# A change to a kernel

A Trainium2 kernel in raw Bass. Each change is traced through the code before it is run; then its result is given, and at the end why.

## The inputs

From the reference program:

~~~python
D_MODEL = 1024
BATCH = 1
SEQ = 512
DEPTH = 2
N_EVEN = (DEPTH + 1) // 2
N_ODD = DEPTH // 2
ALPHA = (2 * DEPTH) ** 0.25
BETA = (8 * DEPTH) ** -0.25
LN_EPS = 1e-5
SC_WIDTH = D_MODEL
SC_KERNEL = 3
SSM_INNER = D_MODEL
SSM_HEADDIM = 64
SSM_HEADS = SSM_INNER // SSM_HEADDIM
SSM_GROUPS = 2
SSM_STATE = 128
SSM_CONV = 4
SSM_CHUNK = 128
SSM_XBC = SSM_INNER + 2 * SSM_GROUPS * SSM_STATE
MIX0_IN = 3 * SC_WIDTH + SSM_INNER + SSM_XBC + SSM_HEADS
MIX0_OUT = SC_WIDTH + SSM_INNER
FOX_HEADS = 16
FOX_HEADDIM = D_MODEL // FOX_HEADS
FOX_WIDTH = FOX_HEADS * FOX_HEADDIM
FOX_IN = 3 * FOX_WIDTH + FOX_HEADS
FOX_BLOCK = 128
D_FF = 2816
FFN_KERNEL = 3
DEPTH_2 = 1
HEAD_DIM = 64
DIFF_HEADS = 8
DIFF_VDIM = 2 * HEAD_DIM
NSA_HEADS = 16
NSA_GROUPS = 4
NSA_HPG = NSA_HEADS // NSA_GROUPS
CMP_BLOCK = 32
CMP_STRIDE = 16
CMP_HIDDEN = 256
SEL_BLOCK = 64
SEL_TOP = 16
WINDOW = 512
FORCED_SCORE = 1e4
D_FF_2 = 4 * D_MODEL
ROPE_THETA = 10000.0
EPS = 1e-6
Q_BLOCK = 128
def setup_inputs(seed=0):
    out = dict(first_inputs(seed))
    for name, value in second_inputs(seed + 1).items():
        if name != "x":
            out[name + "_2"] = value
    return out
def setup_inputs(seed=0):
    import zlib
    import numpy as np
    out = dict(_drawn_inputs(seed))
    spreads = {}
    factors = {'ssm_conv_b': 5.913,
     'ssm_d': 2.97,
     'ssm_norm_g': 8.0,
     'ffn_conv_b': 8.0,
     'ln_mix_g_2': 3.545,
     'diff_q_norm_g_2': 6.493,
     'diff_k_norm_g_2': 6.451,
     'diff_lambda_q1_2': 7.604,
     'diff_lambda_k1_2': 6.443,
     'diff_lambda_q2_2': 3.028,
     'diff_subln_g_2': 7.355,
     'nsa_q_norm_g_2': 8.0,
     'nsa_k_norm_g_2': 8.0,
     'cmp_pos_k_2': 8.0,
     'cmp_pos_v_2': 3.751,
     'ln_mlp_g_2': 3.297}
    for name, (base, spread) in spreads.items():
        noise = np.random.default_rng([zlib.crc32(name.encode()), seed]).standard_normal(out[name].shape)
        drawn = base * np.exp(spread * noise) if base else spread * noise
        out[name] = __import__('jax').numpy.asarray(drawn.astype(out[name].dtype))
    for name, factor in factors.items():
        out[name] = (out[name] * factor).astype(out[name].dtype)
    return out
~~~

## The kernel

This version passes the check below. Parts that the changes do not touch are left out, as marked.

~~~python
import math
from collections import namedtuple
from contextlib import ExitStack
import numpy as np
import concourse.bass as bass
from concourse import mybir
F32, F32R, BF16 = mybir.dt.float32, mybir.dt.float32r, mybir.dt.bfloat16
ALU = mybir.AluOpType
ACT = mybir.ActivationFunctionType
AX = mybir.AxisListType.X
P = 128
SEQ, DM = 512, 1024
NC_ = SEQ // P
KT = DM // P
DEPTH = 2
ALPHA = (2 * DEPTH) ** 0.25
# ... lines 17 to 21 left out
FT = DFF // P
# ... lines 23 to 31 left out
def build(nc, A, out):
# ... lines 33 to 35 left out
    def place(name, shape, dt=F32, at=None):
        size = int(np.prod(shape[1:])) * (2 if dt == BF16 else 4)
        if at is None:
# ... lines 39 to 43 left out
    def sems(prefix, names):
        return namedtuple(prefix, names)(*[sem(f"{prefix}_{n}") for n in names.split()])
    def shared(prefix, names):
        return (namedtuple(prefix, names + " at"), namedtuple(prefix + "_at", names),
                {n: sem(f"{prefix}_{n}") for n in names.split()}, {n: 0 for n in names.split()})
# ... lines 49 to 55 left out
    WH = place("WH", [P, 2, 1024], F32R)
    WL = place("WL", [P, 2, 1024], F32R)
    X = place("X", [P, KT, SEQ])
# ... lines 59 to 91 left out
        return place(name, shape, dt, at=arena + int(kb * 1024))
    PS = ctx.enter_context(nc.psum_tensor("PS", [P, 8, 512], F32))
# ... lines 94 to 101 left out
    def hi(act, b, U, i, u):
        slot = u % 2
        act.wait_ge(raw_loaded[slot], 16 * ((b + u) // 2 + 2) + 8 * U * i)
        act.wait_ge(unit_done, b + u + 1 + U * i)
        act.activation(WH[:, slot, :], RAW[:, slot, :], ACT.Copy).then_inc(hi_ready, 1)
    def lo(dve, b, U, i, u):
        slot = u % 2
        dve.wait_ge(hi_ready, b + u + 3 + U * i)
        dve.tensor_tensor(WL[:, slot, :], RAW[:, slot, :], WH[:, slot, :], ALU.subtract).then_inc(lo_ready, 1)
    def mm3(pe, o, wh, wl, ah, al, first, last, rhs_is_weight=False):
        if rhs_is_weight:
            pe.matmul(o, ah, wh, start=first, stop=False)
            pe.matmul(o, al, wh, start=False, stop=False)
            return pe.matmul(o, ah, wl, start=False, stop=last)
        pe.matmul(o, wh, ah, start=first, stop=False)
        pe.matmul(o, wh, al, start=False, stop=False)
        return pe.matmul(o, wl, ah, start=False, stop=last)
    def at_start(i, u):
        return isinstance(i, int) and i == 0 and u == 0
    def unit_fm(pe, b, U, i, u, o, ah, al, tile_ready=None):
        slot = u % 2
        pe.wait_ge(lo_ready, b + u + 1 + U * i)
        for k in range(KT):
            if tile_ready is not None and at_start(i, u):
                tile_ready(k)
            last = mm3(pe, o, WH[:, slot, k * P:(k + 1) * P], WL[:, slot, k * P:(k + 1) * P],
                       ah[:, k, :], al(k) if callable(al) else al[:, k, :], k == 0, k == KT - 1)
        last.then_inc(unit_done, 1)
    early_s = shared("early", "half hi lo")
    ex, e0, e1, em = (turn(early_s, half=2, hi=2, lo=2) for _ in range(4))
    def early_hi(act, b, s):
        for u in range(2):
            act.wait_ge(raw_loaded[u], 16 * ((b + u) // 2 + 2))
            act.wait_ge(s.half, s.at.half + u + 1)
            act.activation(WH[:, u, 0:512], RAW[:, u, 0:512], ACT.Copy).then_inc(s.hi, 1)
    def rest_hi(act, b, u):
        act.wait_ge(unit_done, b + u + 1)
        act.activation(WH[:, u, 512:1024], RAW[:, u, 512:1024], ACT.Copy).then_inc(hi_ready, 1)
    def early_lo(dve, b, s):
        for u in range(2):
            dve.wait_ge(s.hi, s.at.hi + u + 1)
            dve.tensor_tensor(WL[:, u, 0:512], RAW[:, u, 0:512], WH[:, u, 0:512], ALU.subtract).then_inc(s.lo, 1)
    def rest_lo(dve, b, u):
        dve.wait_ge(hi_ready, b + u + 3)
        dve.tensor_tensor(WL[:, u, 512:1024], RAW[:, u, 512:1024], WH[:, u, 512:1024], ALU.subtract).then_inc(lo_ready, 1)
    def unit_halves(pe, b, u, o, ah, al, s):
        for k in range(KT):
            if k == 0:
                pe.wait_ge(s.lo, s.at.lo + u + 1)
            if k == 4:
                pe.wait_ge(lo_ready, b + u + 3)
            last = mm3(pe, o, WH[:, u, k * P:(k + 1) * P], WL[:, u, k * P:(k + 1) * P], ah[:, k, :],
                       al(k) if callable(al) else al[:, k, :], k == 0, k == KT - 1)
        last.then_inc(unit_done, 1)
    def unit_pair(pe, b, banks, tile_ready, ah=XH, al=XL, early=None):
        for k in range(KT):
            tile_ready(k)
            for u in range(2):
                if k == 0:
                    pe.wait_ge(lo_ready, b + u + 1)
                last = mm3(pe, banks[u], WH[:, u, k * P:(k + 1) * P], WL[:, u, k * P:(k + 1) * P],
                           ah[:, k, :], al(k) if callable(al) else al[:, k, :], k == 0, k == KT - 1)
                if k == 3 and early is not None:
# ... lines 165 to 167 left out
    def unit_tm(pe, b, U, i, u, banks, k0, before=None, tile_ready=None):
        slot = u % 2
        pe.wait_ge(lo_ready, b + u + 1 + U * i)
        for k in range(2):
            w = slice(k * 512, (k + 1) * 512)
            if tile_ready is not None:
                tile_ready(k0 + k)
            for c in range(NC_):
                if k0 + k == 0 and before is not None:
                    before(c)
                last = mm3(pe, banks(c), WH[:, slot, w], WL[:, slot, w],
# ... lines 179 to 256 left out
    def barrier(e, key, wait=True):
# ... lines 258 to 349 left out
    def setup_act(act):
        act.wait_ge(su.zero, 1)
        act.activation(NM[:, 0:1], EPS[:, 0:1], ACT.Copy)
        def tile(f):
            if f % 2:
                act.wait_ge(su.tr, f + 1)
                act.activation(XH[:, f, :], PS[:, 2 + f % 6, :], ACT.Copy).then_inc(su.hi, 1)
                act.activation(X[:, f, :], PS[:, 2 + f % 6, :], ACT.Copy).then_inc(su.eva, 1)
            else:
                act.wait_ge(su.evd, f // 2 + 1)
                act.activation(XH[:, f, :], X[:, f, :], ACT.Copy).then_inc(su.hi, 1)
        tile(0)
        tile(1)
        for u in range(2):
            act.wait_ge(raw_loaded[u], 16)
            act.wait_ge((su.r0, su.r1)[u], 16)
            act.activation(WH[:, u, :], RAW[:, u, :], ACT.Copy).then_inc(hi_ready, 1)
        for f in range(2, KT):
            tile(f)
        narrow_split_act(act)
    def setup_dve(dve):
        def out_of_psum(f):
            dve.wait_ge(su.tr, f + 1)
            dve.tensor_copy(X[:, f, :], PS[:, 2 + f % 6, :]).then_inc(su.evd, 1)
        def low(f):
            dve.wait_ge(su.hi, f + 1)
            if f % 2:
                dve.wait_ge(su.eva, f // 2 + 1)
            dve.tensor_tensor(XL[:, f, :], X[:, f, :], XH[:, f, :], ALU.subtract).then_inc(su.xl, 1)
        out_of_psum(0)
        out_of_psum(2)
        low(0)
        for u in range(2):
            dve.wait_ge(hi_ready, u + 1)
            dve.tensor_tensor(WL[:, u, :], RAW[:, u, :], WH[:, u, :], ALU.subtract).then_inc(lo_ready, 1)
        for f in range(1, KT):
            if f in (4, 6):
                out_of_psum(f)
            low(f)
        narrow_split_dve(dve)
    def params_pe(pe):
        pe.wait_ge(su.par, 16 * len(PARAM_ROWS))
        for g in range(5):
            last = pe.transpose(PS[:, 6 + g // 4, (g % 4) * P:(g % 4) * P + ROWS_OF[g]], PROW[0:ROWS_OF[g], g, :],
                                IDF[0:ROWS_OF[g], 0:ROWS_OF[g]])
        last.then_inc(su.tr, 1)
    def params_dve(dve):
        dve.wait_ge(su.tr, KT + 1)
        for g in range(5):
            dve.tensor_copy(PCOL[:, COL_OF[g]:COL_OF[g] + ROWS_OF[g]],
                            PS[:, 6 + g // 4, (g % 4) * P:(g % 4) * P + ROWS_OF[g]])
        dve.drain()
    def narrow_split_act(act):
        act.wait_ge(su.small, 48)
        act.activation(SW[0][0][:, :, :], SWR[:, :, 0:32], ACT.Copy).then_inc(su.sw, 1)
        act.activation(SW[1][0][:, :, :], SWR[:, :, 32:80], ACT.Copy).then_inc(su.sw, 1)
    def narrow_split_dve(dve):
        dve.wait_ge(su.sw, 2)
        dve.tensor_tensor(SW[0][1][:, :, :], SWR[:, :, 0:32], SW[0][0][:, :, :], ALU.subtract).then_inc(su.sw, 1)
        dve.tensor_tensor(SW[1][1][:, :, :], SWR[:, :, 32:80], SW[1][0][:, :, :], ALU.subtract).then_inc(su.sw, 1)
    YH = a_("YH", 0, [P, 16, SEQ], F32R)
    YL = a_("YL", 32, [P, 16, SEQ], F32R)
    XSF = a_("XSF", 64, [P, KT, SEQ])
    BF = a_("BF", 80, [P, 2, SEQ])
    CF = a_("CF", 84, [P, 2, SEQ])
    XP = a_("XP", 96, [P, 4, SEQ + 8])
    XQ = a_("XQ", 104.25, [P, 4, SEQ])
    ACST = a_("ACST", 116.25, [HEADS, SEQ])
    LT = a_("LT", 104, [P, 7, SEQ])
    SQ = (0, 1, 5, 6)
    norm_s = shared("norm", "res sum ev mean cent sq ssq var std dg bc tmp px hi xl")
    def norm_turn(xl=KT):
        return turn(norm_s, res=KT, sum=1, ev=2, mean=1, cent=KT, sq=KT, ssq=4, var=1, std=1, dg=1, bc=1, tmp=KT,
                    px=KT, hi=KT if xl else 0, xl=xl)
    def rms_turn(cent):
        return turn(norm_s, ev=1, cent=cent, sq=KT, ssq=4, var=1, std=1, dg=1, bc=1, tmp=KT, hi=KT, xl=KT)
    def normed(pe, s):
        return lambda k: pe.wait_ge(s.xl, s.at.xl + k + 1)
    FOLD = 1.0 / (64 * DM)
    def fold_pe(pe, bank, tile, ready, done, n=2):
        w = P // n
        for j in range(KT // n):
            ready(j)
            for hh in range(n):
                last = pe.matmul(PS[w * hh:w * hh + w, bank, :], ONES[:, 0:w], tile(n * j + hh), start=j == 0,
                                 stop=j == KT // n - 1)
            done(j, last)
# ... lines 437 to 447 stand in the diff
    def ssq_pe(pe, s, nth=1, bufs=SQ):
        fold_pe(pe, 0, lambda m: LT[:, bufs[m % len(bufs)], :], lambda j: pe.wait_ge(s.sq, s.at.sq + 2 * j + 2),
                lambda j, last: last.then_inc(s.ssq, 1))
        pe.wait_ge(s.ev, s.at.ev + nth)
        for c in range(NC_):
            last = pe.matmul(PS[:, 6, c:c + 1], LT[:, 2, c * P:(c + 1) * P], ONES[:, 0:1], start=True, stop=True)
        last.then_inc(s.var, 1)
        fill_pe(pe, 5)
        pe.wait_ge(s.dg, s.at.dg + 1)
        pe.matmul(PS[:, 7, :], ONES[:, :], LT[:, 4, :], start=True, stop=True).then_inc(s.bc, 1)
        fill_pe(pe, 8)
    def evac_act(act, s, bank, nth, scale=FOLD):
        act.activation(LT[:, 2, :], PS[:, bank, :], ACT.Copy, scale=scale).then_inc(s.ev, 1)
    def square_act(act, s, ready, nth, eps, bufs=SQ):
        n = len(bufs)
        for m in range(KT):
            ready(m)
            if m >= n:
                act.wait_ge(s.ssq, s.at.ssq + (m - n) // 2 + 1)
            act.activation(LT[:, bufs[m % n], :], X[:, m, :], ACT.Square).then_inc(s.sq, 1)
        act.wait_ge(s.ssq, s.at.ssq + 4)
        evac_act(act, s, 0, nth)
        act.wait_ge(s.var, s.at.var + 1)
# ... lines 471 to 480 stand in the diff
                act.wait_ge(s.tmp, s.at.tmp + m + 1)
                act.activation(XH[:, m, :], LT[:, SQ[m % 4], :], ACT.Identity, bias=PCOL[:, b + m:b + m + 1],
                               scale=PCOL[:, g + m:g + m + 1]).then_inc(s.hi, 1)
    def rstd_dve(dve, s):
        dve.wait_ge(s.std, s.at.std + 1)
        dve.reciprocal(LT[:, 3, 4:4 + NC_], LT[:, 3, 0:NC_])
        dve.drain()
# ... lines 488 to 498 stand in the diff
        dve.wait_ge(s.mean, s.at.mean + 1)
        for m in range(KT):
            dve.tensor_tensor(X[:, m, :], X[:, m, :], PS[:, 1, :], ALU.subtract).then_inc(s.cent, 1)
        rstd_dve(dve, s)
        for m in range(KT + 2):
            if m < KT:
                if m >= 4:
                    dve.wait_ge(s.px, s.at.px + m - 3)
                    if split:
                        dve.wait_ge(s.hi, s.at.hi + m - 3)
                dve.tensor_tensor(LT[:, SQ[m % 4], :], X[:, m, :], PS[:, 7, :], ALU.mult).then_inc(s.tmp, 1)
            if split and m >= 2:
                k = m - 2
                dve.wait_ge(s.px, s.at.px + k + 1)
                dve.wait_ge(s.hi, s.at.hi + k + 1)
                dve.tensor_tensor(XL[:, k, :], X[:, k, :], XH[:, k, :], ALU.subtract).then_inc(s.xl, 1)
    def ln_pool(pool, s, g, b):
        for m in range(KT):
            pool.wait_ge(s.tmp, s.at.tmp + m + 1)
            pool.tensor_scalar(X[:, m, :], LT[:, SQ[m % 4], :], PCOL[:, g + m:g + m + 1], PCOL[:, b + m:b + m + 1],
                               ALU.mult, ALU.add).then_inc(s.px, 1)
    def rms_act(act, s, g, ready, bufs=SQ):
        square_act(act, s, ready, 1, 1, bufs)
        for m in range(KT):
            act.wait_ge(s.tmp, s.at.tmp + m + 1)
            act.activation(XH[:, m, :], LT[:, SQ[m % 4], :], ACT.Copy, scale=PCOL[:, g + m:g + m + 1]).then_inc(s.hi, 1)
    def rms_dve(dve, s, g, bank_ready=None, after_res=None):
        if bank_ready is not None:
            for m in range(KT):
                bank_ready(dve, m)
                dve.tensor_tensor(X[:, m, :], X[:, m, :], PS[:, m, :], ALU.add).then_inc(s.cent, 1)
            after_res(dve)
        rstd_dve(dve, s)
        for m in range(KT + 2):
            if m < KT:
                dve.tensor_tensor(LT[:, SQ[m % 4], :], X[:, m, :], PS[:, 7, :], ALU.mult).then_inc(s.tmp, 1)
                dve.drain()
            if m >= 2:
                k = m - 2
                dve.wait_ge(s.hi, s.at.hi + k + 1)
                dve.scalar_tensor_tensor(out=XL[:, k, :], in0=LT[:, SQ[k % 4], :], scalar=PCOL[:, g + k:g + k + 1],
                                         in1=XH[:, k, :], op0=ALU.mult, op1=ALU.subtract).then_inc(s.xl, 1)
    tail_s = shared("tail", "bank")
    def tail_of(name):
        return (name, turn(tail_s, bank=6))
    def bank_ready(tail):
        name, s = tail
        def wait(e, m):
            if m % 4 == 3:
                e.wait_ge(unit_done, first[name] + size[name][0] * size[name][1] - (m == 3))
            else:
                e.wait_ge(s.bank, s.at.bank + m // 4 * 3 + m % 4 + 1)
        return wait
    def split_tail(fn, e, name):
        def body(i):
            for u in range(2):
                if not (isinstance(i, int) and 2 * i + u == 2 * size[name][1] - 1):
                    ring_step(fn, e, name, i, u)
# ... lines 557 to 565 stand in the diff
                slot = u % 2
                pe.wait_ge(lo_ready, first[name] + u + 1 + 2 * i)
                for k in range(2):
                    if arrives is not None:
                        arrives(u, 2 * i + k)
                    for m in range(4):
                        w = slice(k * 512 + m * P, k * 512 + (m + 1) * P)
# ... lines 573 to 579 stand in the diff
            if behind is not None and at_start(i, 0):
                pe.wait_ge(stage_end, 4 * passed["pe"])
        loop(pe, name, body, peel=1 if arrives is None else n - 1, peel_last=True)
    def split_only(fn, e, name):
        def body(i):
            for u in range(size[name][0]):
                ring_step(fn, e, name, i, u)
        loop(e, name, body)
    FH = a_("FH", 0, [P, FT, SEQ], F32R)
    FL = a_("FL", 44, [P, FT, SEQ], F32R)
    UP = a_("UP", 88, [P, 4, SEQ + 8])
    UT = a_("UT", 97, [P, 4, SEQ])
    FY = a_("FY", 105, [P, 2, SEQ])
    ffn_s = shared("ffn", "copied conv silu y hi")
    def ffn_turn():
        return turn(ffn_s, copied=4 + 2 * FT, conv=4 + 2 * FT, silu=2 + FT, y=FT, hi=2 + FT)
    def ffn_up_pe(pe, l, s, tile_ready, es):
        name = f"up{l}"
        def body(i):
            if at_start(i, 0):
                unit_pair(pe, first[name], (PS[:, 0, :], PS[:, 1, :]), tile_ready, early=es)
                for u in range(2):
                    pe.wait_ge(s.copied, s.at.copied + u + 3)
                    unit_halves(pe, first[name], u, PS[:, 2 + u, :], XH, XL, es)
                return
            for u in range(4):
                if not at_start(i, 0):
                    pe.wait_ge(s.copied, s.at.copied + 4 * i + u + 1)
                unit_fm(pe, first[name], 4, i, u, PS[:, u, :], XH, XL)
        loop(pe, name, body, peel=1)
    def ffn_up_act(act, l, s):
        name = f"up{l}"
        act.drain().then_inc(s.copied, 4)
        act.drain().then_inc(s.silu, 2)
        act.drain().then_inc(s.hi, 2)
        def body(i):
            for u in range(4):
                if isinstance(i, int) and u < 2:
                    rest_hi(act, first[name], u)
                else:
                    ring_step(hi, act, name, i, u)
                act.wait_ge(s.conv, s.at.conv + 4 * i + u + 1)
                act.activation(UP[:, u, 2:2 + SEQ], PS[:, u, :], ACT.Copy).then_inc(s.copied, 1)
                if u % 2:
                    jj = u // 2
                    act.wait_ge(s.conv, s.at.conv + 4 * i + u + 5)
                    act.activation(UT[:, u, :], UT[:, u, :], ACT.Silu).then_inc(s.silu, 1)
                    act.wait_ge(s.y, s.at.y + 2 * i + jj + 1)
                    act.activation(FH[:, ds(2 * i + jj, 1), :], FY[:, jj:jj + 1, :], ACT.Copy).then_inc(s.hi, 1)
        loop(act, name, body, peel=1)
    def ffn_up_dve(dve, l, s):
        name = f"up{l}"
        dve.memset(UP[:, :, 0:2], 0.0)
        dve.drain().then_inc(s.conv, 4)
        def body(i):
            for u in range(4):
                if isinstance(i, int) and u < 2:
                    rest_lo(dve, first[name], u)
                else:
                    ring_step(lo, dve, name, i, u)
                jj = u // 2
                j = 2 * i + jj
                col = C_FW + l * 132 + (u % 2) * FT + j
                dve.wait_ge(s.copied, s.at.copied + 4 * i + u + 5)
                tap = [PCOL[:, ds(col + 44 * t, 1)] for t in range(3)]
                bias = PCOL[:, ds(C_FB + l * 44 + (u % 2) * FT + j, 1)]
                dve.tensor_scalar(UT[:, u, :], UP[:, u, 0:SEQ], tap[0], bias, ALU.mult, ALU.add)
                dve.drain()
                dve.scalar_tensor_tensor(out=UT[:, u, :], in0=UP[:, u, 1:1 + SEQ], scalar=tap[1],
                                         in1=UT[:, u, :], op0=ALU.mult, op1=ALU.add)
                dve.drain()
                dve.scalar_tensor_tensor(out=UT[:, u, :], in0=UP[:, u, 2:2 + SEQ], scalar=tap[2],
                                         in1=UT[:, u, :], op0=ALU.mult, op1=ALU.add).then_inc(s.conv, 1)
                if u % 2:
# ... lines 654 to 656 left out
                    dve.tensor_tensor(FL[:, ds(j, 1), :], FY[:, jj:jj + 1, :], FH[:, ds(j, 1), :], ALU.subtract)
# ... lines 658 to 680 left out
    def narrow_fm_pe(pe, s, bank, sw, c0, c1):
        for k in range(KT):
            last = mm3(pe, PS[0:c1 - c0, bank, :], sw[0][:, k, c0:c1], sw[1][:, k, c0:c1], XH[:, k, :], XL[:, k, :],
                       k == 0, k == KT - 1)
        last.then_inc(s.fm, 1)
    def narrow_turn_pe(pe, s, bank, n, buf):
        pe.wait_ge(s.copied, s.at.copied + 1)
        for c in range(NC_):
            last = pe.transpose(PS[:, bank + 1, c * n:(c + 1) * n], buf[0:n, c * P:(c + 1) * P], IDF[0:n, 0:n])
        return last
    def narrow_pe(pe, s, bank, sw, c0, c1, buf):
        narrow_fm_pe(pe, s, bank, sw, c0, c1)
        return narrow_turn_pe(pe, s, bank, c1 - c0, buf)
    def narrow_dve(dve, s, bank, n, buf):
        dve.wait_ge(s.fm, s.at.fm + 1)
        dve.tensor_copy(buf[0:n, :], PS[0:n, bank, :]).then_inc(s.copied, 1)
# ... lines 697 to 770 left out
    def xbc_dve(dve):
# ... lines 772 to 774 left out
        for n in range(12):
            if n < 2:
                rest_lo(dve, first["xbc"], n)
            else:
                lo(dve, first["xbc"], 4, n // 4, n % 4)
# ... lines 780 to 837 left out
    ga = sems("ga", "copied ch y hi lo")
    zg = sems("zg", "silu u")
    gn = [turn(norm_s, ev=1, sq=4, ssq=2, var=1, std=1, dg=1, bc=1, tmp=4, hi=4, xl=4) for _ in range(GROUPS)]
    def mixer_unit_pe(pe, n):
# ... lines 842 to 855 left out
        else:
            half, i = divmod(n - N_GATE - N_Z, 4)
            if i == 0 and half == 0:
                pe.wait_ge(ga.hi, KT)
                pe.wait_ge(ga.lo, KT)
# ... lines 861 to 863 left out
            slot = i % 2
            pe.wait_ge(lo_ready, first["out0a"] + 4 * half + i + 1)
            for k in range(2):
                for m in range(4):
                    w = slice(k * 512 + m * P, k * 512 + (m + 1) * P)
                    last = mm3(pe, PS[:, 4 * half + m, :], WH[:, slot, w], WL[:, slot, w], YH[:, 2 * i + k, :],
# ... lines 870 to 1059 left out
    def mixer_dve(dve):
        dve.memset(CHP[:, 0:2], 0.0)
        dve.wait_ge(sd.exps, 1)
        for n in range(N_GATE + N_Z + N_OUT):
            z = n - N_GATE
            if n and n % 3 == 0 and n <= N_GATE:
                j = n // 3 - 1
                dve.wait_ge(ga.hi, j + 1)
                dve.tensor_tensor(YL[:, j, :], CY[:, :], YH[:, j, :], ALU.subtract).then_inc(ga.lo, 1)
# ... lines 1069 to 1118 left out
            mixer_stream(lo, dve, n)
# ... lines 1120 to 1143 left out
    def tm_pe(pe, name, s, behind=None, tile_ready=None, ahead_of=None):
        for q in range(size[name][1]):
            def free(c):
                if q >= 2 or behind == "tm":
                    pe.wait_ge(s.left, s.at.left + 4 * (q - 2) + c + 1)
                elif q == 0 and behind == "fm":
                    pe.wait_ge(s.left, s.at.left)
            for u in range(4):
                if ahead_of is not None:
# ... lines 1153 to 1159 left out
    def tm_act(act, name, s, dst, beside=None):
        for q in range(size[name][1]):
            for u in range(4):
                ring_step(hi, act, name, q, u)
                if beside is not None:
# ... lines 1165 to 1167 left out
    def foxqk_pe(pe):
        name, s = "foxqk", fq
        def body(i):
            if at_start(i, 0):
# ... lines 1172 to 1178 left out
            if at_start(i, 0):
# ... lines 1180 to 1192 left out
        chunk, at = PTAT[b]
# ... lines 1194 to 1200 left out
    def pair_scores_pe(pe, s, t, sub, query, key, bias=None):
# ... lines 1202 to 1207 left out
        for qb, c0 in SUBS[sub]:
            n = (qb + 1) * P
            if bias is not None:
# ... lines 1211 to 1231 left out
        for hh, b, at in CHUNKS[chunk]:
# ... lines 1233 to 1245 left out
    def pair_pe(pe, s, n, Px, PTx, query, key, value, bias=None, first_values=None, per_out=1, begun=0, first_turn=None):
        for t in range(n + 2):
# ... lines 1248 to 1251 left out
            if t >= 2:
# ... lines 1253 to 1256 left out
                if k % per_out == 0 and first_values is not None:
                    first_values(pe, o)
                pair_values_pe(pe, s, k, k % per_out == 0 and first_values is None, PTx, value)
            if t == 1 and first_turn is not None:
# ... lines 1261 to 1346 left out
    def pair_pool(pool, s, n, Px, gate=None):
        for t in range(n):
            for sub in range(3):
                pool.wait_ge(s.rw, s.at.rw + 3 * t + sub + 1)
                for qb, _ in SUBS[sub]:
                    for hh in range(2):
                        col = 8 * (t % 2) + NMCOL[qb] + hh
                        p = Px[:, t % 2, hh, POFF[qb]:POFF[qb] + (qb + 1) * P]
                        pool.tensor_scalar(p, p, RW[:, col:col + 1], 1.0 if gate is None else gate(t, hh, qb),
# ... lines 1356 to 1393 left out
    def foxqk_stage_dve(dve):
        def body(i):
            for u in range(2):
                ring_step(lo, dve, "foxqk", i, u)
# ... lines 1398 to 1439 left out
    def foxv_stage_dve(dve):
# ... lines 1441 to 1455 left out
        for n in range(8):
            ring_step(lo, dve, "foxv", n // 4, n % 4)
# ... lines 1458 to 1543 left out
    def dleft_of(e, bank, body):
        e.wait_ge(ld.left, ld.at.left + 4 * body + bank + 1)
    def dturn_pe(pe, tiles, bank):
        for k in tiles:
            src, f = (TQ, k) if k < KT else (TK, k - KT)
            for c in range(NC_):
                last = pe.transpose(PS[:, bank + f % 4, c * P:(c + 1) * P], src[:, c, f * P:(f + 1) * P], IDF[:, :])
            last.then_inc(rd.tr, 1)
    def dturned_act(act, tiles, bank):
        for k in tiles:
            dst, f, scale = (DQF, k, SCALE) if k < KT else (DKF, k - KT, 1.0)
            act.wait_ge(rd.tr, rd.at.tr + k + 1)
            act.activation(dst[:, f, :], PS[:, bank + f % 4, :], ACT.Copy, scale=scale).then_inc(rd.ev, 1)
# ... lines 1557 to 1624 left out
    def dproj_dve(dve):
        for n in range(24):
            lo(dve, bd, 0, 0, n)
# ... lines 1628 to 1656 left out
        for b, at in DCHUNKS[chunk]:
# ... lines 1658 to 1790 left out
    sp2 = sems("sp2", "tr hi lo")
# ... lines 1792 to 1795 left out
    def left_of(e, bank, body):
        e.wait_ge(lf.left, lf.at.left + 4 * body + bank + 1)
# ... lines 1798 to 1805 left out
    BODY = (0, 4, 0, 0, 4)
    HID = (PS[:, 0, 0:2 * P], PS[:, 2, 0:2 * P])
    CMPH = TINY[:, 256:512]
    def split_pe(pe, tiles):
        for f in tiles:
            if f < 4:
                left_of(pe, f, 1)
            else:
                pe.wait_ge(sp2.lo, f - 3)
# ... lines 1815 to 1843 left out
    def query_turn_pe(pe, tiles, bank):
        for f in tiles:
            for c in range(NC_):
                last = pe.transpose(PS[:, bank + f % 4, c * P:(c + 1) * P], TQ[:, c, f * P:(f + 1) * P], IDF[:, :])
# ... lines 1848 to 1867 left out
    def mix2_unit_pe(pe, n):
        if n < GA or GB <= n < GC:
            body, u = (n // 4, n % 4) if n < GA else (3 + (n - GB) // 4, n % 4)
            bank = BODY[body]
# ... lines 1872 to 1881 left out
            unit_tm(pe, b2, 0, 0, n, lambda c: PS[:, bank + c, :], 2 * u, before)
        elif n < GB:
            jj, gate = divmod(n - GA, 2)
            bank = 4 + 2 * (jj % 2) + gate
            if jj >= 2 and gate == 0:
                pe.wait_ge(gd.y, jj - 1)
            if n == GA:
                pe.wait_ge(sp2.lo, KT)
            unit_fm(pe, b2, 0, 0, n, PS[:, bank, :], *((XH, XL) if gate else (YDH, YDL)))
# ... lines 1891 to 1965 left out
    def tm_out_act(act, body, dst):
        bank = BODY[body]
        for c in range(NC_):
            for d, c0, c1 in dst:
                last = act.activation(d[:, c, :] if d is not TQ else TQ[:, c, 512 * (body - 1):512 * body],
                                      PS[:, bank + c, c0:c1], ACT.Copy)
            last.then_inc(lf.left, 1)
    def cmp_shift_act(act, n, groups):
        for g in groups:
            half, bank = slice((g % 2) * HD, (g % 2 + 1) * HD), 2 * n + g // 2
            act.activation(KC2[0:HD, g, :], PS[half, bank, :], ACT.Copy)
            act.activation(KC2[HD:P, g, 0:SEQ - 1], PS[half, bank, 1:SEQ], ACT.Copy)
# ... lines 1978 to 1981 left out
    def query_act(act, tiles, bank):
        for f in tiles:
            act.wait_ge(rq.tr, rq.at.tr + f + 1)
            act.activation(QF[:, f, :], PS[:, bank + f % 4, :], ACT.Copy, scale=SCALE).then_inc(rq.ev, 1)
# ... lines 1986 to 2186 left out
    def mix2_dve(dve):
        for n in range(STEPS2):
            lo(dve, b2, 0, 0, n)
# ... lines 2190 to 2203 left out
            elif 8 <= n <= 11:
                for f in ((0, 1, 2), (3, 4, 5), (6, 7), ())[n - 8]:
                    dve.wait_ge(sp2.hi, f + 1)
                    dve.scalar_tensor_tensor(out=YDL[:, f, :], in0=PS[:, 4 + f % 4, :], scalar=PCOL[:, C_SUB:C_SUB + 1],
                                             in1=YDH[:, f, :], op0=ALU.mult, op1=ALU.subtract).then_inc(sp2.lo, 1)
# ... lines 2209 to 2313 left out
    mg = sems("mg", "free y hi lo")
# ... lines 2315 to 2331 left out
    def merge_dve(dve):
        early_lo(dve, first["merge"], em)
        for jj in range(KT):
            if jj < 2:
                rest_lo(dve, first["merge"], jj)
            else:
                lo(dve, first["merge"], 0, 0, jj)
            dve.wait_ge(unit_done, first["merge"] + jj + 1)
            dve.tensor_tensor(MT[:, jj % 2, :], SGN[:, jj, :], PS[:, jj, :], ALU.mult).then_inc(mg.free, 1)
            dve.drain()
            dve.tensor_tensor(MT[:, jj % 2, :], MT[:, jj % 2, :], GD[:, jj, :], ALU.add).then_inc(mg.y, 1)
            dve.wait_ge(mg.hi, jj + 1)
            dve.tensor_tensor(MXL[:, jj, :], MT[:, jj % 2, :], MXH[:, jj, :], ALU.subtract).then_inc(mg.lo, 1)
    MH = a_("MH", 0, [P, 16, SEQ], F32R)
    ML = a_("ML", 32, [P, 16, SEQ], F32R)
    RL = a_("RL", 64, [P, 4, SEQ])
    up_s = shared("up", "relu y hi")
    def mlp_up(name, s, add=None, after=None, turn_pe=None, turned_act=None, behind=None):
        pe_behind, act_behind, dve_behind = behind or (None, None, None)
        def f_pe(pe):
            if add is not None:
                pe.wait_ge(rl.px, rl.at.px + 2)
            def body(i):
                for u in range(2):
                    if after is None or not (isinstance(i, int) and i == 0):
                        pe.wait_ge(s.relu, s.at.relu + 2 * i + u + 1)
                    unit_fm(pe, first[name], 2, i, u, PS[:, u, :], XH, XL,
                            None if after is None else lambda k: pe.wait_ge(after[0], after[1] + k + 1))
                    if turn_pe is not None and isinstance(i, int):
                        turn_pe(pe, 2 * i + u)
                    if pe_behind is not None and isinstance(i, int):
                        pe_behind(pe, 2 * i + u)
            loop(pe, name, body, peel=5 if turn_pe is not None else 2 if behind is not None else 0)
        def f_act(act):
            act.drain().then_inc(s.relu, 2)
            def body(i):
                for u in range(2):
                    ring_step(hi, act, name, i, u)
                    act.wait_ge(unit_done, first[name] + 2 * i + u + 1)
                    act.wait_ge(s.y, s.at.y + 2 * i + u + 1)
                    act.activation(RL[:, u, :], PS[:, u, :], ACT.Relu).then_inc(s.relu, 1)
                    act.wait_ge(s.y, s.at.y + 2 * i + u + 3)
                    act.activation(MH[:, ds(2 * i + u, 1), :], RL[:, 2 + u:3 + u, :], ACT.Copy).then_inc(s.hi, 1)
                    if turned_act is not None and isinstance(i, int):
                        turned_act(act, 2 * i + u)
                    if act_behind is not None and isinstance(i, int):
                        act_behind(act, 2 * i + u)
            loop(act, name, body, peel=5 if turned_act is not None else 2 if behind is not None else 0)
        def f_dve(dve):
            dve.drain().then_inc(s.y, 2)
            if add is not None:
                add_banks(dve, add)
            def body(i):
                for u in range(2):
                    ring_step(lo, dve, name, i, u)
                    dve.wait_ge(s.relu, s.at.relu + 2 * i + u + 3)
                    dve.tensor_tensor(RL[:, 2 + u, :], RL[:, u, :], RL[:, u, :], ALU.mult).then_inc(s.y, 1)
                    dve.wait_ge(s.hi, s.at.hi + 2 * i + u + 1)
                    dve.tensor_tensor(ML[:, ds(2 * i + u, 1), :], RL[:, 2 + u:3 + u, :], MH[:, ds(2 * i + u, 1), :],
                                      ALU.subtract)
                    dve.drain()
                    if dve_behind is not None and isinstance(i, int):
                        dve_behind(dve, 2 * i + u)
            loop(dve, name, body, peel=2 if behind is not None else 0)
        return f_pe, f_act, f_dve, None
    def add_banks(dve, done):
        dve.wait_ge(rl.tmp, rl.at.tmp + 1)
        for m in range(0, KT, 2):
            for k in (m, m + 1):
                dve.tensor_tensor(LT[:, SQ[k % 4], :], PS[:, k, :], LT[:, MUL, :], ALU.mult).then_inc(rl.px, 1)
            dve.drain()
            for k in (m, m + 1):
                dve.tensor_tensor(X[:, k, :], X[:, k, :], LT[:, SQ[k % 4], :], ALU.add).then_inc(done, 1)
    n0, n1, n2, n3 = (norm_turn(xl=n) for n in (KT, KT, KT, 0))
    f0, f1 = ffn_turn(), ffn_turn()
    ua, ub = (turn(up_s, relu=2 + 16, y=2 + 16, hi=16) for _ in range(2))
    fin = sems("fin", "half tr ev tail out st")
    OT = a_("OT", 72, [P, NC_, DM])
    r0 = rms_turn(0)
# ... lines 2411 to 2428 stand in the diff
    def down1_norms(behind):
# ... lines 2430 to 2445 stand in the diff
    BY_TOKEN, MUL = 3, 4
    def out2_norm():
        name = "out2"
        tail = tail_of(name)
        ready = bank_ready(tail)
        g = C_ML2
        def f_pe(pe):
            def arrives(u, k):
                if u == 0:
                    pe.wait_ge(mg.lo, k + 1)
                elif k == 0:
                    pe.wait_ge(mg.free, KT)
            kmajor_pe(pe, name, MXH, MXL, None, tail, True, arrives)
        def all_but_two(fn, e):
            def body(i):
                for u in range(2):
                    if not (isinstance(i, int) and i == size[name][1] - 1):
                        ring_step(fn, e, name, i, u)
            loop(e, name, body, peel_last=True)
        def gain_act(act, tiles):
            for m in tiles:
                act.wait_ge(rl.cent, rl.at.cent + m + 1)
                act.activation(XH[:, m, :], X[:, m, :], ACT.Copy, scale=PCOL[:, g + m:g + m + 1]).then_inc(rl.hi, 1)
        def f_act(act):
            all_but_two(hi, act)
            ring_step(hi, act, name, size[name][1] - 1, 0)
            gain_act(act, range(0, 7))
            ring_step(hi, act, name, size[name][1] - 1, 1)
            gain_act(act, range(7, KT))
            for m in range(KT):
                act.activation(SQM[:, m, :], X[:, m, :], ACT.Square).then_inc(rl.sq, 1)
        def low_dve(dve, tiles):
            for m in tiles:
                dve.wait_ge(rl.hi, rl.at.hi + m + 1)
                dve.scalar_tensor_tensor(out=XL[:, m, :], in0=X[:, m, :], scalar=PCOL[:, g + m:g + m + 1],
                                         in1=XH[:, m, :], op0=ALU.mult, op1=ALU.subtract).then_inc(rl.xl, 1)
        def add_dve(dve, tiles):
            for m in tiles:
                ready(dve, m)
                dve.tensor_tensor(X[:, m, :], X[:, m, :], PS[:, m, :], ALU.add).then_inc(rl.cent, 1)
        def f_dve(dve):
            all_but_two(lo, dve)
            add_dve(dve, range(0, 4))
            ring_step(lo, dve, name, size[name][1] - 1, 0)
            low_dve(dve, range(0, 3))
            add_dve(dve, range(4, KT))
            low_dve(dve, range(3, KT))
            ring_step(lo, dve, name, size[name][1] - 1, 1)
        return f_pe, f_act, f_dve, None, AHEAD
    def square_sum_pe(pe, n):
        if n == 1:
            def summed(j, last):
                if j == 1:
                    last.then_inc(rl.ssq, 1)
            fold_pe(pe, 4, lambda m: SQM[:, m, :], lambda j: pe.wait_ge(rl.sq, rl.at.sq + 4 * j + 4), summed, 4)
        elif n == 2:
            pe.wait_ge(rl.ev, rl.at.ev + 1)
            for c in range(NC_):
                last = pe.matmul(PS[:, 6, c:c + 1], LT[:, 2, c * P:(c + 1) * P], ONES[:, 0:1], start=True, stop=True)
            last.then_inc(rl.var, 1)
        elif n == 3:
            pe.wait_ge(rl.dg, rl.at.dg + 1)
            for c in range(NC_):
                last = pe.matmul(PS[:, 7, c * P:(c + 1) * P], ONES[:, :], LT[:, 5, c * P:(c + 1) * P], start=True, stop=True)
            last.then_inc(rl.bc, 1)
    def square_sum_act(act, n):
        if n == 1:
            act.wait_ge(rl.ssq, rl.at.ssq + 1)
            act.activation(LT[:, 2, :], PS[:, 4, :], ACT.Copy, scale=2 * FOLD).then_inc(rl.ev, 1)
        elif n == 3:
            act.wait_ge(rl.bc, rl.at.bc + 1)
            act.activation(LT[:, MUL, :], PS[:, 7, :], ACT.Copy).then_inc(rl.tmp, 1)
# ... lines 2518 to 2527 left out
    def residual_turn_pe(pe, n):
# ... lines 2529 to 2534 left out
        for c in range(NC_):
            last = pe.transpose(PS[:, 2 + f % 2, c * P:(c + 1) * P], X[:, f, c * P:(c + 1) * P], IDF[:, :])
# ... lines 2537 to 2544 left out
    def last_down_pe(pe):
# ... lines 2546 to 2548 left out
        def body(i):
            for u in range(2):
                pe.wait_ge(lo_ready, first[name] + u + 1 + 2 * i)
                for k in range(2):
                    for c in range(NC_):
                        w = slice(k * 512, (k + 1) * 512)
                        t = slice(c * P, (c + 1) * P)
                        begin = i == 0 and k == 0
                        end = i == n - 1 and k == 1
                        last = mm3(pe, PS[:, 4 * u + c, :], WH[:, u, w], WL[:, u, w], MH[:, 2 * i + k, t],
                                   ML[:, 2 * i + k, t], begin, end, rhs_is_weight=True)
                        if end and u == 1 and c < 3:
                            last.then_inc(fin.tail, 1)
# ... lines 2562 to 2566 left out
    def last_down_dve(dve):
        name = "mdnb"
        split_only(lo, dve, name)
        for u in range(2):
            for c in range(NC_):
                if u == 0 and c == 0:
                    dve.wait_ge(unit_done, first[name] + 15)
                elif u == 1 and c < 3:
                    dve.wait_ge(fin.tail, c + 1)
# ... lines 2576 to 2580 left out
    def stages(e, kind):
        fns = STAGES[kind]
        for k, fn in enumerate(fns):
            if fn is not None:
                fn(e)
            barrier(e, kind, wait=not (plan[k][-1] == ALL or kind == "pe" and plan[k][-1] == AHEAD))
    plan = [
# ... lines 2588 to 2590 left out
        with_norm("out0b", YH[:, 8:16, :], YL[:, 8:16, :], n0, C_LMG, C_LMB, fresh=False,
# ... lines 2592 to 2594 left out
        with_norm("down0", FH, FL, n1, C_LFG, C_LFB, (f0.copied, f0.at.copied + 4 + 2 * FT)),
# ... lines 2596 to 2608 left out
        mlp_up("mupa", ua, after=(rl.xl, rl.at.xl), behind=(square_sum_pe, square_sum_act, square_sum_dve)) + (AHEAD,),
        (lambda e: kmajor_pe(e, "mdna", MH, ML, (ua.relu, ua.at.relu + 2 + 16)), lambda e: split_only(hi, e, "mdna"),
         lambda e: split_only(lo, e, "mdna"), None),
# ... lines 2612 to 2617 left out
    def _(sp):
        x_part(sp, 0, 0, su.xa)
        for name, U, bodies, src in STREAM:
            b = first[name]
            def body(i):
                for u in range(U):
                    slot = u % 2
# ... lines 2625 to 2635 left out
                    dst = RAW[:, slot, :].rearrange("p (k c) -> p k c", k=s.shape[1])
                    sp.dma_start(dst, s).then_inc(raw_loaded[slot], 16)
# ... lines 2638 to 2691 left out
~~~

## The check

Each version is built for the chip and then run in the instruction-level simulator with its race detector on. The run must end, and the outputs must be finite and agree with the reference within bounds. A version can fail by a data race, a semaphore race, a deadlock, NaN or inf, wrong values, a read of memory that it has not written, or a refusal by the build. The simulator fills memory that was never written with NaN and refuses most reads of bytes that still belong to an earlier tile.

## Change 1, to the kernel above

~~~diff
--- before.py
+++ after.py
@@ -437,11 +437,11 @@
     def fill_pe(pe, n):
         for _ in range(n):
             pe.matmul(PS[:, 5, :], WH[:, 0, 0:P], WH[:, 0, 512:1024], start=True, stop=True)
-    def ln_pe(pe, s):
+    def ln_pe(pe, s, bank=0):
         def summed(j, last):
             if j == 1:
                 last.then_inc(s.sum, 1)
-        fold_pe(pe, 0, lambda m: X[:, m, :], lambda j: pe.wait_ge(s.res, s.at.res + 4 * j + 4), summed, 4)
+        fold_pe(pe, bank, lambda m: X[:, m, :], lambda j: pe.wait_ge(s.res, s.at.res + 4 * j + 4), summed, 4)
         pe.wait_ge(s.ev, s.at.ev + 1)
         pe.matmul(PS[:, 1, :], ONES[:, :], LT[:, 2, :], start=True, stop=True).then_inc(s.mean, 1)
         ssq_pe(pe, s, 2)
@@ -471,10 +471,10 @@
         act.activation(LT[:, 3, 0:NC_], PS[:, 6, 0:NC_], ACT.Sqrt, bias=EPS[:, eps:eps + 1]).then_inc(s.std, 1)
     def root_table_act(act):
         act.activation(LT[:, 3, 8:9], EPS[:, 0:1], ACT.Sqrt)
-    def ln_act(act, s, g, b, split=True):
+    def ln_act(act, s, g, b, split=True, bank=0):
         root_table_act(act)
         act.wait_ge(s.sum, s.at.sum + 1)
-        evac_act(act, s, 0, 1, 2 * FOLD)
+        evac_act(act, s, bank, 1, 2 * FOLD)
         square_act(act, s, lambda m: act.wait_ge(s.cent, s.at.cent + m + 1), 2, 0)
         if split:
             for m in range(KT):
@@ -488,11 +488,11 @@
         dve.tensor_tensor(LT[:, 4, :].rearrange("p (c t) -> p c t", c=NC_), IDF[:, :].unsqueeze(1).to_broadcast([P, NC_, P]),
                           LT[:, 3, 4:4 + NC_].unsqueeze(2).to_broadcast([P, NC_, P]), ALU.mult).then_inc(s.dg, 1)
         dve.wait_ge(s.bc, s.at.bc + 1)
-    def ln_dve(dve, s, g, b, split=True, bank_ready=None, after_res=None):
+    def ln_dve(dve, s, g, b, split=True, bank_ready=None, after_res=None, bank=0):
         for m in range(KT):
             if bank_ready is not None:
                 bank_ready(dve, m)
-            dve.scalar_tensor_tensor(out=X[:, m, :], in0=X[:, m, :], scalar=ALPHA, in1=PS[:, m, :],
+            dve.scalar_tensor_tensor(out=X[:, m, :], in0=X[:, m, :], scalar=ALPHA, in1=PS[:, (m + bank) % KT, :],
                                      op0=ALU.mult, op1=ALU.add).then_inc(s.res, 1)
         if after_res is not None:
             after_res(dve)
@@ -557,9 +557,9 @@
         loop(e, name, body, peel_last=True)
     def last_step(fn, name):
         return lambda e: ring_step(fn, e, name, size[name][1] - 1, 1)
-    def kmajor_pe(pe, name, ah, al, behind=None, tail=None, fresh=True, arrives=None):
+    def kmajor_pe(pe, name, ah, al, behind=None, tail=None, fresh=True, arrives=None, bank=0):
         U, n = size[name]
-        if behind is not None:
+        if behind is not None and bank == 0:
             pe.wait_ge(*behind)
         def body(i):
             for u in range(2):
@@ -573,7 +573,7 @@
                         a = (flat(ah[:, ds(2 * i + k, 1), :]), flat(al[:, ds(2 * i + k, 1), :]))
                         begin = fresh and isinstance(i, int) and i == 0 and k == 0
                         end = isinstance(i, int) and i == n - 1 and k == 1
-                        last = mm3(pe, PS[:, 4 * u + m, :], WH[:, slot, w], WL[:, slot, w], *a, begin, end)
+                        last = mm3(pe, PS[:, (4 * u + m + bank) % KT, :], WH[:, slot, w], WL[:, slot, w], *a, begin, end)
                         if end and tail is not None and m < 3:
                             last.then_inc(tail[1].bank, 1)
                 last.then_inc(unit_done, 1)
@@ -2411,18 +2411,19 @@
     rl = turn(norm_s, cent=KT, sq=KT, ssq=1, ev=1, var=1, dg=1, bc=1, tmp=1, px=KT, hi=KT, xl=KT)
     def with_norm(name, ah, al, n, g, b, behind=None, fresh=True, nxt=None):
         tail = tail_of(name)
+        bank = 4 if behind is not None else 0
         def f_pe(pe):
-            kmajor_pe(pe, name, ah, al, behind, tail, fresh)
-            ln_pe(pe, n)
+            kmajor_pe(pe, name, ah, al, behind, tail, fresh, None, bank)
+            ln_pe(pe, n, bank)
         def f_act(act):
             split_only(hi, act, name)
-            ln_act(act, n, g, b)
+            ln_act(act, n, g, b, True, bank)
             if nxt is not None:
                 act.activation(LT[:, 3, 9:10], EPS[:, 0:1], ACT.Silu)
                 early_hi(act, first[nxt[0]], nxt[1])
         def f_dve(dve):
             split_tail(lo, dve, name)
-            ln_dve(dve, n, g, b, True, bank_ready(tail), last_step(lo, name))
+            ln_dve(dve, n, g, b, True, bank_ready(tail), last_step(lo, name), bank)
             if nxt is not None:
                 early_lo(dve, first[nxt[0]], nxt[1])
         return f_pe, f_act, f_dve, (lambda pool: ln_pool(pool, n, g, b)), AHEAD
@@ -2430,16 +2431,16 @@
         name, n, r, g, b = "down1", n3, r0, C_LFG + 8, C_LFB + 8
         tail = tail_of(name)
         def f_pe(pe):
-            kmajor_pe(pe, name, FH, FL, behind, tail)
-            ln_pe(pe, n)
+            kmajor_pe(pe, name, FH, FL, behind, tail, True, None, 4)
+            ln_pe(pe, n, 4)
             ssq_pe(pe, r, 1, (2, 3, 4))
         def f_act(act):
             split_only(hi, act, name)
-            ln_act(act, n, g, b, False)
+            ln_act(act, n, g, b, False, 4)
             rms_act(act, r, C_MG2, lambda m: act.wait_ge(n.px, n.at.px + m + 1), (2, 3, 4))
         def f_dve(dve):
             split_tail(lo, dve, name)
-            ln_dve(dve, n, g, b, False, bank_ready(tail), last_step(lo, name))
+            ln_dve(dve, n, g, b, False, bank_ready(tail), last_step(lo, name), 4)
             rms_dve(dve, r, C_MG2)
         return f_pe, f_act, f_dve, (lambda pool: ln_pool(pool, n, g, b)), AHEAD
     SQM = a_("SQM", 80, [P, KT, SEQ])
~~~

### Trace

1. The diff, in order.
 - `ln_pe`: the sum fold goes to `PS[:, bank]` instead of bank 0.
 - `ln_act`: the first `evac_act` reads `bank`.
 - `ln_dve`: the residual add for tile m reads `PS[:, (m + bank) % KT, :]`.
 - `kmajor_pe`: the opening `pe.wait_ge(*behind)` now runs only when `bank == 0`.
 - `kmajor_pe`: output bank becomes `(4 * u + m + bank) % KT`.
 - `with_norm`: `bank = 4 if behind is not None else 0`, passed to all three engines.
 - `down1_norms`: bank 4 passed everywhere.

2. Does the rotation agree between writer and reader? With bank = 4, u = 0 writes banks 4, 5, 6, 7 for m = 0..3, and u = 1 writes (4 + m + 4) % 8 = 0, 1, 2, 3. DVE tile 0 reads bank 4, tile 3 bank 7, tile 4 bank 0, tile 7 bank 3. `bank_ready` asks tail counts 1..3 for tiles 0..2, unit_done at U*n - 1 for tile 3, tail counts 4..6 for tiles 4..6, and the full unit_done for tile 7. Each count is posted by the matmul that ends that tile's bank. Values match.

3. `out0b` has no `behind` and `fresh=False`. It gets bank 0, so it still accumulates on banks `4 * half + m`, which `mixer_unit_pe` wrote. The partial sums stay where they were.

4. Does the sum fold into bank 4 hit an unread result? `fold_pe` with n = 4 waits for res >= 4 before its first write. Residual tiles 0..3 read banks 4..7, so bank 4 has been read by then. DVE goes on with banks 0..3 while PE writes bank 4: disjoint banks. ACT evacuates the same bank after `s.sum`, which follows the j = 1 wait for res >= 8.

5. The mean goes to bank 1 after `s.ev`, hence after all eight residual reads. `ssq_pe` folds squares into bank 0, whose last reader was residual tile 4, also earlier. Its evacuation still reads bank 0. Bank 6 (variance), bank 7 (broadcast) and bank 5 (`fill_pe`) are written after res has reached 8 as well. The norm part is closed.

6. Now the removed wait. For `down0`, `behind` is `(f0.copied, f0.at.copied + 4 + 2 * FT)`, FT = 22, so at + 48. `ffn_up_act` posts 4 at the start by drain and one per copy, 44 copies: 48 means that the last copy, number 43, has left bank 3. `ffn_up_pe` uses banks 0..3 only, so u = 0 of the down projection on banks 4..7 needs no such wait. u = 1 goes to banks 0..3 and does need something. Does `lo_ready` supply it?

7. The ring's offset decides. Setup splits two units before any step: hi_ready and lo_ready reach 2. After that `hi(b, n)` waits for raw_loaded `16 * ((b + n) // 2 + 2)` and unit_done b + n + 1, so at step n it splits the weights of unit n + 2. `lo` waits hi_ready b + n + 3 and brings lo_ready to b + n + 3. With b = first["up0"] and 44 units, first["down0"] = b + 44 when the stages follow one another in the stream. PE for down u = 0 waits lo_ready b + 45, reached at up step 42. For u = 1 it waits b + 46, reached at up step 43. Both splits are made inside the up stage, not by `split_only` of the down stage.

8. The order inside up step 43 (i = 10, u = 3). ACT: `ring_step(hi, ...)`, then `act.wait_ge(s.conv, ...)`, then `act.activation(UP[:, u, 2:2 + SEQ], PS[:, u, :], ACT.Copy)` reading bank 3. DVE: `ring_step(lo, ...)`, then `dve.wait_ge(s.copied, s.at.copied + 4 * i + u + 5)`, which is at + 48. So lo_ready b + 46 is posted after hi of step 43 but before DVE has waited for copy 43. DVE's latest wait on copied before it is step 42's, at + 47: copies 0..42 done. Banks 0, 1 and 2 are therefore covered through DVE. Bank 3 is not.

9. Is bank 3 ordered by some other PE wait? In the up stage, PE's last wait on copied is at + 4*10 + 3 + 1 = at + 44, which is copy 39, the previous use of bank 3. In `kmajor_pe`, body 0 has only the lo_ready waits, since `arrives` is None. The line `pe.wait_ge(stage_end, 4 * passed["pe"])` stands at body level after the whole u loop, so it comes after u = 1, k = 0, m = 3 has written bank 3 with start=True. It protects bodies 1 onward only.

10. Could the barrier between the up stage and the down stage hold PE? The up stage's plan entry is left out. `stages` skips the PE wait when the entry ends in AHEAD or ALL. A `behind` wait on copies followed by a late stage_end wait inside the first body has a use only if PE enters without the barrier; had it waited there, both would be satisfied already. The printed code thus points to a PE that runs ahead.

11. By time, u = 0 of body 0 issues 2 * 4 * 3 = 24 matmuls of 512 columns before u = 1, while ACT's copy 43 needs unit 43 done and conv of step 39. In practice the copy likely finishes first, so values probably stay right. Time is not an order, though: ACT reading bank 3 and PE writing bank 3 have no semaphore path between them. The Trainium skill's PSUM page states that a TensorE write and another engine's access in one bank and quadrant must be guarded by semaphore, and the hardware does not arbitrate.

12. FH and FL tiles 0 and 1, read in body 0, were written at up steps 1 and 3, and DVE posted lo_ready b + 45 and b + 46 long after. Later tiles stand behind the stage_end wait. `down1_norms` has the same shape with bank 4, and so presumably the same exposure; its argument `behind` is left out. Whether the other norm stage passes `behind` is also left out. Nothing suggests a deadlock: a wait was removed and no count changed.

13. Weighing: the bank rotation and the norm reads are consistent, and the values should match. The fault met first is the unordered pair on bank 3 at down0, i = 0, u = 1, m = 3, against ACT's last copy of up0. The race detector is expected to report it as a data race. The remaining doubt is the hidden plan entry for the up stage and the hidden `ring_step`.

Verdict before the run: it fails with a data race (chance of passing: 12 in 100).

### Result

The version failed with a data race.

~~~text
PsumBankConflict: PSUM bank conflict (core 0): PE WRITE(PS) and the earlier Activation READ(PS) both use PSUM bank 3, partitions 0-31, and nothing orders them: the earlier instruction is Activation instruction #385 and engine PE is only synchronized with Activation instructions through #384.
Prior Instruction I-2349 : ACT Activation wait:S[ffn_conv]>=R[Activation_tmp_2346] out=[dt.float32@UP_95_set+1562:[[2080, 128], [1, 512]]] in=[dt.float32@PS_set+1536:[[4096, 128], [1, 512]], 0, 1, 0] func=ActivationFunctionType.Copy  update:S[ffn_copied]++1
Current Instruction I-10116 :  PE Matmult out=[dt.float32@PS_set+1536:[[4096, 128], [1, 512]]] in=[dt.float32r@FH_93_set:[[11264, 128], [1, 512]], dt.float32r@WH_50_set+1408:[[2048, 128], [1, 128]]] start_tensor_calc=True stop_tensor_calc=False tile_size=(128, 128) tile_position=(0, 0) 
~~~

## Trying a fix

Steps 6, 8 and 9 of the trace found this: the message's PE write to `PS` bank 3, with `FH` tile 0, is `down0` body 0, u = 1, m = 3. Activation #385 is the `UP` copy posting `ffn_copied`; PE is ordered only through #384. The `behind` wait belongs before u = 1, which covers `down1` too.

~~~diff
--- before.py
+++ after.py
@@ -565,4 +565,6 @@
             for u in range(2):
                 slot = u % 2
+                if behind is not None and bank != 0 and u == 1 and at_start(i, 0):
+                    pe.wait_ge(*behind)
                 pe.wait_ge(lo_ready, first[name] + u + 1 + 2 * i)
                 for k in range(2):
~~~

PE now waits for all 48 counts of `f0.copied` before `down0` touches banks 0 to 3, while u = 0 still starts on banks 4 to 7. Copy 43 needs nothing from the down projection, so no deadlock follows, and no count changes. `down1` gets the same order if its left-out `behind` has the same form. The main doubt is a left-out norm stage whose `behind` also guards banks 4 to 7 or its operands. Chance of passing: 86 in 100.

The patched version passed the check.

The pass confirms that waiting on `behind` before u = 1 of body 0 gives the missing order; the patched version was not run on a chip. It cures the fault and keeps the rotation and the early u = 0, giving up only an early start of u = 1. That `down1` is covered too rests on its left-out `behind` argument, a guess in the cause which the forecast hedges; no run tested that stage alone.

## Why change 1 failed

The rule is on the Trainium skill's PSUM page: a TensorE write and a ScalarE read that meet in one bank and quadrant are not arbitrated and raise an error, so a semaphore has to order them. Before the change the opening `pe.wait_ge(*behind)` did that for every bank of `down0`. A chip is exposed too; whether the two would overlap in time is not run.

The trace in hindsight. The forecast was right. Steps 8 and 9 decided it: `lo_ready` reaches back only to the last `hi`, and PE's own last wait on `copied`, at + 44, covers copies 0 to 39. The counts of those steps hold.

Step 7 assumed the stream order, and step 10 inferred from the printed waits that PE enters without the barrier, the plan entry being left out. The report settles that PE was not held until the last copy. Step 3 rested on a plan call printed only in part. Step 11's timing remains a guess, not run. Step 12 suspected `down1_norms` as well; its `behind` argument is not printed, and the patched version waits there too wherever `behind` is given.

To carry over. When PSUM banks are rotated so that a stage can start early and its opening wait is dropped, list every bank of the first body and find, for each one that the previous stage still reads, the wait that orders it. A weight-ready semaphore may reach back only to the instruction just before the last evacuation.
